# A change to a kernel

A Trainium2 kernel in Tile. Each change is traced through the code before it is run; then its result is given, and at the end why.

## The inputs

From the reference program:

~~~python
D_MODEL = 1024
BATCH = 1
SEQ = 256
DEPTH = 2
GRID_W = 64
CTX_LEN = 256
N_MOD = 9
D_FF = 2816
N_BRANCH = 4
BRANCH_WIDTH = D_MODEL // 2
GLA_HEADS = 4
GLA_DV = BRANCH_WIDTH // GLA_HEADS
GLA_DK = GLA_DV // 2
GLA_RANK = 16
GLA_NORMALIZER = 16.0
GLA_CHUNK = 64
SGU_GROUPS = 4
SGU_GC = BRANCH_WIDTH // SGU_GROUPS
SGU_CHUNK = 128
FNET_GROUPS = 4
FNET_GC = BRANCH_WIDTH // FNET_GROUPS
CONV_TAPS = 3
EPS = 1e-6
IN_SIZES = (GLA_HEADS * GLA_DK, GLA_HEADS * GLA_DK, BRANCH_WIDTH, BRANCH_WIDTH, 2 * GLA_RANK,
            BRANCH_WIDTH, BRANCH_WIDTH, BRANCH_WIDTH, BRANCH_WIDTH, BRANCH_WIDTH, BRANCH_WIDTH)
COL_Q = GLA_HEADS * GLA_DK
COL_K = 2 * GLA_HEADS * GLA_DK
COL_V = COL_K + BRANCH_WIDTH
COL_R = COL_V + BRANCH_WIDTH
COL_A = COL_R + 2 * GLA_RANK
IN_WIDTH = COL_A + 6 * BRANCH_WIDTH
kernel_name = 'hybrid_gla_sgu_fnet_conv_dit_block'
_drawn_inputs = setup_inputs
def setup_inputs(seed: int = 0) -> dict:
    key = jax.random.key(seed)
    ks = jax.random.split(key, 22)
    def nrm(k, shape, scale):
        return scale * jax.random.normal(k, shape, jnp.float32)
    return {
        'x': nrm(ks[0], (BATCH, SEQ, D_MODEL), 1.0),
        'c': nrm(ks[1], (BATCH, D_MODEL), 1.0),
        'ctx': nrm(ks[2], (BATCH, CTX_LEN, D_MODEL), 1.0),
        'c_ctx': nrm(ks[3], (D_MODEL,), 1.0),
        'w_ada': nrm(ks[4], (DEPTH, D_MODEL, N_MOD * D_MODEL), 0.5 * D_MODEL ** -0.5),
        'b_ada': nrm(ks[5], (DEPTH, N_MOD * D_MODEL), 0.02),
        'g_norm': 1.0 + nrm(ks[6], (DEPTH, 3, D_MODEL), 0.05),
        'w_ff1': nrm(ks[7], (DEPTH, 2, D_MODEL, D_FF), D_MODEL ** -0.5),
        'w_ff3': nrm(ks[8], (DEPTH, 2, D_MODEL, D_FF), D_MODEL ** -0.5),
        'w_ff2': nrm(ks[9], (DEPTH, 2, D_FF, D_MODEL), D_FF ** -0.5),
        'w_in': nrm(ks[10], (DEPTH, D_MODEL, IN_WIDTH), D_MODEL ** -0.5),
        'w_gla_a2': nrm(ks[11], (DEPTH, 2, GLA_RANK, GLA_HEADS * GLA_DK), GLA_RANK ** -0.5),
        'b_gla_a2': 2.0 + nrm(ks[12], (DEPTH, 2, GLA_HEADS * GLA_DK), 0.1),
        'g_gla_norm': 1.0 + nrm(ks[13], (DEPTH, GLA_HEADS, GLA_DV), 0.05),
        'w_sgu': nrm(ks[14], (DEPTH, SGU_GROUPS, SGU_CHUNK, SGU_CHUNK), 0.5 * SGU_CHUNK ** -0.5),
        'b_sgu': 1.0 + nrm(ks[15], (DEPTH, SGU_GROUPS, SGU_CHUNK), 0.1),
        'w_conv': nrm(ks[16], (DEPTH, CONV_TAPS, BRANCH_WIDTH), CONV_TAPS ** -0.5),
        'w_branch': nrm(ks[17], (DEPTH, N_BRANCH, BRANCH_WIDTH, D_MODEL), BRANCH_WIDTH ** -0.5),
        'w_gate': nrm(ks[18], (DEPTH, N_BRANCH, D_MODEL, D_MODEL), D_MODEL ** -0.5),
        'b_gate': nrm(ks[19], (DEPTH, N_BRANCH, D_MODEL), 0.02),
        'w_out': nrm(ks[20], (DEPTH, D_MODEL, D_MODEL), D_MODEL ** -0.5),
        'g_final': 1.0 + nrm(ks[21], (D_MODEL,), 0.05),
    }
def setup_inputs(seed=0):
    import zlib
    import numpy as np
    out = dict(_drawn_inputs(seed))
    spreads = {}
    factors = {'b_gla_a2': 53.184, 'g_gla_norm': 7.203, 'b_gate': 8.0, 'w_gla_a2': 8.0, 'b_sgu': 2.702}
    for name, (base, spread) in spreads.items():
        noise = np.random.default_rng([zlib.crc32(name.encode()), seed]).standard_normal(out[name].shape)
        drawn = base * np.exp(spread * noise) if base else spread * noise
        out[name] = jnp.asarray(drawn.astype(out[name].dtype))
    for name, factor in factors.items():
        out[name] = (out[name] * factor).astype(out[name].dtype)
    return out
~~~

## The kernel

This version passes the check below.

~~~python
from contextlib import ExitStack
import concourse.bass as bass
import concourse.tile as tile
from concourse import mybir
from concourse._compat import with_exitstack
F32 = mybir.dt.float32
F32R = mybir.dt.float32r
U8 = mybir.dt.uint8
AF = mybir.ActivationFunctionType
ALU = mybir.AluOpType
D = 1024
KT = 8
FT = 22
PARTS = [(0, 8), (8, 7), (15, 7)]
LAT = (0, 256)
CTX = (256, 256)
BOTH = (0, 512)
EPS = 1e-6
RING = 4
RAW = 3
EVERY = (30 * 512, 36 * 256)
ADA_TAGS = ["gx", "gy", "gf", "gq"]
class _Unit:
    def __init__(self, chunks, fn):
        self.chunks = chunks
        self.fn = fn
class _Program:
    CAP = {"w": RAW, "ada": 2, "ada0": 4}
    def __init__(self, nc, pool):
        self.nc, self.pool = nc, pool
        self.units = []
        self.side = []
        self.nada = 0
        self.wait = False
        self.work, self.every = 0, 0
    def add(self, chunks, fn):
        self.units.append(_Unit(chunks, fn))
    def fetch(self, spec):
        nc, pool = self.nc, self.pool
        kind, src = spec
        n = src.free_size()
        if kind == "w":
            raw = pool.tile([128, 1024], F32, tag="raw", name="raw", bufs=RAW)
        else:
            tag = ADA_TAGS[self.nada % len(ADA_TAGS)]
            self.nada += 1
            raw = pool.tile([128, 1024], F32, tag=tag, name="ada_raw")
        nc.sync.dma_start(out=raw[:, :n], in_=src)
        return raw, n
    def split(self, raw, n):
        nc, pool = self.nc, self.pool
        hi = pool.tile([128, 1024], F32R, tag="whi", name="whi", bufs=RING)
        lo = pool.tile([128, 1024], F32R, tag="wlo", name="wlo", bufs=RING)
        nc.scalar.copy(hi[:, :n], raw[:, :n])
        nc.vector.tensor_tensor(lo[:, :n], raw[:, :n], hi[:, :n].bitcast(F32), ALU.subtract)
        return hi, lo
    def tick(self, force=False):
        if not force and self.work < self.every:
            return
        self.work = 0
        while self.side:
            try:
                next(self.side[0])
                return
            except StopIteration:
                self.side.pop(0)
    def drain(self):
        while self.side:
            self.tick(True)
    def ahead(self, need=-1):
        while True:
            while self.nf < len(self.flat):
                uj, spec = self.flat[self.nf]
                kind = spec[0]
                if uj > need and self.fetched[kind] >= self.CAP[kind]:
                    break
                if kind == "w" and self.fetched[kind] >= RAW:
                    break
                self.fetched[kind] += 1
                self.raws.append(self.fetch(spec))
                self.nf += 1
            if self.ns >= self.nf:
                return
            uj, spec = self.flat[self.ns]
            kind = spec[0]
            if kind == "w":
                if self.held >= (1 if self.wait and uj > need else RING):
                    return
                self.held += 1
                self.fetched["w"] -= 1
                t = self.split(*self.raws[self.ns])
            else:
                t = self.raws[self.ns][0]
            self.raws[self.ns] = None
            self.got.setdefault(uj, []).append(t)
            self.ns += 1
    def release(self):
        self.held -= 1
        self.freed += 1
        self.ahead()
    def run(self):
        self.flat = [(ui, s) for ui, u in enumerate(self.units) for s in u.chunks]
        self.got, self.raws, self.nf, self.ns, self.held = {}, [], 0, 0, 0
        self.fetched = dict.fromkeys(self.CAP, 0)
        for ui, u in enumerate(self.units):
            self.ahead(ui)
            self.freed = 0
            u.fn(*self.got.pop(ui, []))
            for kind, _ in u.chunks[self.freed:]:
                if kind == "w":
                    self.held -= 1
                else:
                    self.fetched[kind] -= 1
@with_exitstack
def kernel_body(ctx: ExitStack, tc: tile.TileContext, I, out: bass.AP):
    nc = tc.nc
    V, S, G, T = nc.vector, nc.scalar, nc.gpsimd, nc.tensor
    cp = ctx.enter_context(tc.tile_pool(name="const", bufs=1))
    pool = ctx.enter_context(tc.tile_pool(name="work", bufs=1))
    ps = ctx.enter_context(tc.tile_pool(name="ps", bufs=1, space=bass.MemoryType.PSUM))
    dr = ctx.enter_context(tc.tile_pool(name="dr", bufs=1, space=bass.MemoryType.DRAM))
    P = _Program(nc, pool)
    def mm_ps(name="mm"):
        return ps.tile([128, 512], F32, tag="mm", name=name, bufs=5)
    def sm_ps(name="sm"):
        return ps.tile([128, 512], F32, tag="sm", name=name, bufs=3)
    def tmp(name="tmp"):
        return pool.tile([128, 512], F32, tag="tmp", name=name, bufs=5)
    def const(name, shape, eng=S):
        t = cp.tile(shape, F32, tag=name, name=name)
        eng.dma_start(out=t, in_=I[name])
        return t
    x = pool.tile([128, KT, 512], F32, tag="x", name="x")
    cvec = const("cvec", [128, KT, 2])
    ident = const("ident", [128, 128])
    gnorm = const("gnorm", [128, 6, KT])
    bada = const("bada", [128, 2, 72])
    ones = cp.tile([128, 128], F32, tag="ones", name="ones")
    V.memset(ones, 1.0)
    mhalf = cp.tile([128, 16], F32, tag="mhalf", name="mhalf")
    V.memset(mhalf, -0.5)
    cond = cp.tile([128, KT, 32], F32, tag="cond", name="cond")
    V.memset(cond, 0.0)
    S.activation(out=cond[:, :, 0:2], in_=cvec, func=AF.Silu)
    for s in range(2):
        S.dma_start(out=x[:, 4 * s:4 * s + 4, :], in_=I["xT"][:, 4 * s:4 * s + 4, :])
    K_ = {}
    def late_consts():
        K_["qscale"] = const("qscale", [128, 1], G)
        K_["bgla"] = const("bgla", [128, 2, 4], G)
        K_["ggla"] = const("ggla", [128, 2, 4], G)
        K_["bgate"] = const("bgate", [128, 2, 4, KT], G)
        K_["wconv"] = const("wconv", [128, 2, 3, 4], G)
        K_["gfin"] = const("gfin", [128, KT], G)
        maskf = pool.tile([128, 7, 128], F32, tag="gk", name="maskf")
        G.dma_start(out=maskf, in_=I["masks"])
        K_["masks"] = cp.tile([128, 7, 128], U8, tag="masks", name="masks")
        G.tensor_copy(K_["masks"], maskf)
        K_["cs128"] = const("cs128", [128, 256], G)
        K_["c256"] = const("c256", [128, 2, 256], G)
        K_["s256"] = const("s256", [128, 2, 256], G)
    mods = [cp.tile([128, 72, 2], F32, tag=f"mods{l}", name=f"mods{l}") for l in range(2)]
    ada = {}
    def finish_mod(l, m, ns):
        dst = mods[l][:, 8 * m:8 * m + 8, 0:ns]
        if m in (1, 4, 7):
            g = gnorm[:, 3 * l + m // 3, :]
            V.scalar_tensor_tensor(dst, dst, 1.0, g.unsqueeze(2).to_broadcast([128, KT, ns]), ALU.add, ALU.mult)
        elif m in (2, 8):
            V.tensor_scalar(dst, dst, 0.5, None, ALU.mult)
    def ada_first(m, kt):
        def fn(raw):
            if kt == 0:
                ada["ps"] = sm_ps("ada")
            acc = ada["ps"]
            for j in range(4):
                T.matmul(acc[32 * j:32 * j + 32, 0:256], lhsT=cond[:, kt, :],
                         rhs=raw[:, 256 * j:256 * j + 256], start=(kt == 0), stop=(kt == KT - 1))
            if kt == KT - 1:
                ev = tmp("ada_ev")[:, 0:256]
                S.copy(ev, acc[:, 0:256])
                tr = sm_ps("ada_t")
                for u in range(2):
                    T.transpose(tr[:, 128 * u:128 * u + 128], ev[:, 128 * u:128 * u + 128], ident)
                V.tensor_tensor(
                    mods[0][:, 8 * m:8 * m + 8, :].rearrange("p (j u) v -> p u j v", u=2),
                    tr[:, 0:256].rearrange("p (u j w) -> p u j w", u=2, j=4)[:, :, :, 0:2],
                    bada[:, 0, 8 * m:8 * m + 8].rearrange("p (j u) -> p u j", u=2).unsqueeze(3)
                    .to_broadcast([128, 2, 4, 2]),
                    ALU.add,
                )
                finish_mod(0, m, 2)
        return [("ada0", I["wada0"][kt * 128:(kt + 1) * 128, m * 1024:(m + 1) * 1024])], fn
    def load_cond():
        cb = pool.tile([128, 4, 1024], F32, tag="m", name="condb")
        nc.sync.dma_start(out=cb[:, 0:2, :], in_=I["condb"])
        ada["c"] = cb
    def silu_cond():
        cb = ada["c"]
        S.activation(out=cb[:, 0:2, :], in_=cb[:, 0:2, :], func=AF.Silu)
        ada["junk"] = pool.tile([128, 1024], F32, tag="ga", name="junk")
    def ada_unit(l, m, d):
        ns = 1 if l == 1 and m > 4 else 2
        def fn(raw):
            for st in range(ns):
                V.scalar_tensor_tensor(ada["junk"], raw, 1.0, ada["c"][:, st, :],
                                       ALU.mult, ALU.mult, accum_out=mods[l][:, 8 * m + d, st:st + 1])
            if d == KT - 1:
                dst = mods[l][:, 8 * m:8 * m + 8, 0:ns]
                V.tensor_tensor(dst, dst, bada[:, l, 8 * m:8 * m + 8].unsqueeze(2).to_broadcast([128, KT, ns]), ALU.add)
                finish_mod(l, m, ns)
        return [("ada", I["wadaT"][9 * l + m - 2, d])], fn
    def mod(l, m, d, st):
        return mods[l][:, 8 * m + d, st:st + 1]
    def w3(w, nk=KT):
        return w.rearrange("p (k c) -> p k c", c=128)
    def passes(acc, c, w, rhs, k0, nk, first, last, mode="all"):
        c0, cw = c
        hi, lo = w3(w[0]), w3(w[1])
        ops = []
        for k in range(nk):
            xh, xl = rhs(k)
            if mode in ("all", "hi"):
                ops.append((hi[:, k0 + k, :], xh))
            if mode in ("all", "lo"):
                ops.append((hi[:, k0 + k, :], xl))
            if mode in ("all", "hi"):
                ops.append((lo[:, k0 + k, :], xh))
        n = len(ops)
        for i, (a, b) in enumerate(ops):
            T.matmul(acc[:, c0:c0 + cw], lhsT=a, rhs=b[:, c0:c0 + cw],
                     start=bool(first and i == 0), stop=bool(last and i == n - 1))
            P.work += cw
            if i % 3 == 2:
                P.tick()
    st8 = {}
    def hsrc(k):
        return st8["hh"][:, k, :], st8["hl"][:, k, :]
    def split(dst_hi, dst_lo, src, c=BOTH):
        a, b = c[0], c[0] + c[1]
        S.copy(dst_hi[:, a:b], src[:, a:b])
        V.tensor_tensor(dst_lo[:, a:b], src[:, a:b], dst_hi[:, a:b].bitcast(F32), ALU.subtract)
    def gtile(name):
        return (pool.tile([128, 512], F32R, tag="ghi", name=name + "h", bufs=8),
                pool.tile([128, 512], F32R, tag="glo", name=name + "l", bufs=8))
    def new_sq():
        st8["sq"] = pool.tile([128, 512], F32, tag="sq", name="sq", bufs=1)
    def add_sq(d, c, eng=G):
        a, b = c[0], c[0] + c[1]
        x, sq = st8["x"], st8["sq"]
        if d == 0:
            S.activation(out=sq[:, a:b], in_=x[:, d, a:b], func=AF.Square)
            return
        t = tmp("sqt")
        S.activation(out=t[:, a:b], in_=x[:, d, a:b], func=AF.Square)
        (eng if d < KT - 1 else V).tensor_tensor(sq[:, a:b], sq[:, a:b], t[:, a:b], ALU.add)
    def new_h():
        st8["hh"] = pool.tile([128, KT, 512], F32R, tag="hh", name="hh", bufs=1)
        st8["hl"] = pool.tile([128, KT, 512], F32R, tag="hl", name="hl", bufs=1)
    class Norm:
        def __init__(self, l, m):
            self.l, self.m = l, m
            self.p, self.t, self.r, self.ready = {}, {}, None, set()
        def ms(self, c):
            c0 = c[0]
            p = self.p[c] = sm_ps("ms")
            for u in range(2):
                T.matmul(p[:, u:u + 1], lhsT=st8["sq"][:, c0 + 128 * u:c0 + 128 * u + 128],
                         rhs=ones[:, 0:1], start=True, stop=True)
            ms = self.r = pool.tile([128, 16], F32, tag="ms", name="ms", bufs=2)
            V.tensor_scalar(ms[:, 0:2], p[:, 0:2], 1.0 / D, EPS, ALU.mult, ALU.add)
            G.tensor_tensor(ms[:, 2:4], ms[:, 0:2], mhalf[:, 0:2], ALU.pow)
        def diag(self):
            ms = self.r
            dg = self.dg = tmp("dg")[:, 0:256].rearrange("p (u i) -> p u i", u=2)
            V.tensor_tensor(dg, ident.unsqueeze(1).to_broadcast([128, 2, 128]),
                            ms[:, 2:4].unsqueeze(2).to_broadcast([128, 2, 128]), ALU.mult)
        def bc(self, c):
            T.matmul(self.p[c][:, 256:512], lhsT=ones, rhs=self.dg.rearrange("p u i -> p (u i)"),
                     start=True, stop=True)
            return self.p[c][:, 256:512]
        def scaled(self, c):
            l, m, st = self.l, self.m, c[0] // 256
            a, b = c[0], c[0] + c[1]
            bc = self.bc(c)
            ts_ = self.t[c] = []
            for d in range(KT):
                if d % 2 == 0:
                    t2 = tmp("hn")
                t = t2[:, 256 * (d % 2):256 * (d % 2) + 256]
                V.scalar_tensor_tensor(t, st8["x"][:, d, a:b], mod(l, m + 1, d, st), bc, ALU.mult, ALU.mult)
                ts_.append(t)
        def high(self, c):
            l, m, st = self.l, self.m, c[0] // 256
            a, b = c[0], c[0] + c[1]
            if c not in self.t:
                self.scaled(c)
            self.ready.add(c)
            for d in range(KT):
                S.activation(out=st8["hh"][:, d, a:b], in_=self.t[c][d], func=AF.Identity,
                             bias=mod(l, m, d, st), scale=1.0)
        def low(self, c):
            l, m, st = self.l, self.m, c[0] // 256
            a, b = c[0], c[0] + c[1]
            for d in range(KT):
                t, hh = self.t[c][d], st8["hh"][:, d, a:b].bitcast(F32)
                if d % 2:
                    S.activation(out=t, in_=t, func=AF.Identity, bias=mod(l, m, d, st), scale=1.0)
                    G.tensor_tensor(st8["hl"][:, d, a:b], t, hh, ALU.subtract)
                else:
                    V.scalar_tensor_tensor(st8["hl"][:, d, a:b], t, mod(l, m, d, st), hh, ALU.add, ALU.subtract)
    def head_group(ws, accs, streams, done):
        N = st8["norm"]
        for c in streams:
            if c == LAT:
                if LAT not in N.ready:
                    if LAT not in N.t:
                        N.ms(LAT)
                        N.diag()
                    N.high(LAT)
                if CTX not in streams:
                    N.low(LAT)
            for i, (w, acc) in enumerate(zip(ws, accs)):
                passes(acc, c, w, hsrc, 0, KT, True, False, "hi")
                if c == LAT and CTX in streams:
                    if i == 0:
                        N.low(LAT)
                    elif i == 1:
                        N.ms(CTX)
                        N.diag()
                    elif i == 2:
                        N.high(CTX)
                        N.low(CTX)
            for i, (w, acc) in enumerate(zip(ws, accs)):
                passes(acc, c, w, hsrc, 0, KT, False, True, "lo")
                done(i, c)
                if c == streams[-1]:
                    P.release()
    def tail_group(ds_, ws, rhs, nk, streams, gate, after, nxt):
        N = st8["norm"] = nxt
        for c in streams:
            for i, (d, w) in enumerate(zip(ds_, ws)):
                p = mm_ps()
                passes(p, c, w, rhs, 0, nk, True, True)
                if c == CTX and i == 0:
                    new_h()
                    N.ms(LAT)
                residual(p, d, c, gate)
                add_sq(d, c)
                after(d, c)
                if c == CTX:
                    if i == 0:
                        N.diag()
                        P.release()
                    elif i == 1:
                        N.high(LAT)
                    else:
                        P.release()
                        P.release()
                elif c == streams[-1]:
                    P.release()
        if CTX not in streams:
            new_h()
    def residual(acc, d, c, gate):
        streams = [LAT, CTX] if c == BOTH else [c]
        x = st8["x"]
        for s in streams:
            a, b = s[0], s[0] + s[1]
            V.scalar_tensor_tensor(x[:, d, a:b], acc[:, a:b], gate(d, s[0] // 256), x[:, d, a:b],
                                   ALU.mult, ALU.add)
    def add_ffn(l, s, m, streams, after, weave, nxt):
        rng = BOTH if len(streams) == 2 else LAT
        a, b = rng[0], rng[0] + rng[1]
        gs = {}
        def gate(d, st):
            return mod(l, m + 2, d, st)
        def glu(f, p1, p3):
            sg = tmp("sg")
            S.activation(out=sg[:, a:b], in_=p1[:, a:b], func=AF.Silu)
            g = tmp("g")
            V.tensor_tensor(g[:, a:b], sg[:, a:b], p3[:, a:b], ALU.mult)
            gs[f] = gtile("g")
            split(*gs[f], g, rng)
        def w(name, f):
            return ("w", I[name][l, s, f])
        def head(*ws):
            accs = [mm_ps() for _ in ws]
            def done(i, c):
                if c == streams[-1] and i % 2:
                    glu(i // 2, accs[i - 1], accs[i])
            head_group(ws, accs, streams, done)
        def up(f):
            def fn(w1, w3_):
                p1, p3 = mm_ps(), mm_ps()
                passes(p1, rng, w1, hsrc, 0, KT, True, True)
                P.release()
                passes(p3, rng, w3_, hsrc, 0, KT, True, True)
                glu(f, p1, p3)
            return fn
        def down(d, f0, nf, last):
            def fn(w2):
                p = mm_ps()
                passes(p, rng, w2, lambda k: gs[f0 + k], 0, nf, True, True)
                residual(p, d, rng, gate)
                if last:
                    add_sq(d, rng)
                    after(d, rng)
            return fn
        def tail(ds_, f0, nf):
            def fn(*ws):
                tail_group(ds_, ws, lambda k: gs[f0 + k], nf, streams, gate, after, nxt)
            return fn
        for pi, (f0, nf) in enumerate(PARTS):
            fs = list(range(f0, f0 + nf))
            if pi == 0:
                P.add([w(n, f) for f in (0, 1) for n in ("w1", "w3")], head)
                if l == 0 and s == 0:
                    P.add([], late_consts)
                if l == 0:
                    P.add([], silu_cond)
                weave("up0")
                fs = fs[2:]
            for f in fs:
                P.add([w("w1", f), w("w3", f)], up(f))
                weave("up" if pi else "up0")
            lastp = pi == len(PARTS) - 1
            def w2c(d):
                return ("w", I["w2"][l, s, d][:, f0 * 128:(f0 + nf) * 128])
            nd = KT - 3 if lastp else KT
            for d in range(nd):
                if lastp and d == 0:
                    P.add([], lambda: new_sq())
                P.add([w2c(d)], down(d, f0, nf, lastp))
                weave("down")
            if lastp:
                P.add([w2c(d) for d in range(nd, KT)], tail(list(range(nd, KT)), f0, nf))
    def gla_stream(l, c, A, want_o):
        c0 = c[0]
        st = c0 // 256
        Wr, Wl, aT, a2, v = A["Wr"], A["Wl"], A["aT"], A["a2"], A["v"]
        X = pool.tile([128, 4, 256], F32, tag="gx", name="X")
        Y = pool.tile([128, 4, 256], F32, tag="gy", name="Y")
        F = pool.tile([128, 4, 256], F32, tag="gf", name="F")
        K = pool.tile([128, 4, 256], F32, tag="gk", name="K")
        tok = slice(c0, c0 + 256)
        lo_, hi_ = slice(0, 64), slice(64, 128)
        for hp in range(2):
            p = sm_ps("lg")
            for u in range(2):
                T.matmul(p[:, 256 * u:256 * u + 256], lhsT=a2[:, 2 * hp + u, :], rhs=aT[:, tok], start=True, stop=True)
            for u in range(2):
                h = 2 * hp + u
                S.activation(out=X[:, h, :], in_=p[:, 256 * u:256 * u + 256], func=AF.Abs,
                             bias=K_["bgla"][:, l, h:h + 1], scale=1.0)
                V.tensor_scalar(Y[:, h, :], p[:, 256 * u:256 * u + 256], K_["bgla"][:, l, h:h + 1], 0.0,
                                ALU.add, ALU.min)
        yield
        S.activation(out=X, in_=X, func=AF.Exp, scale=-1.0)
        yield
        S.activation(out=X, in_=X, func=AF.Ln, bias=1.0)
        V.tensor_tensor(Y, Y, X, ALU.subtract)
        yield
        S.activation(out=F, in_=Y, func=AF.Exp, scale=1.0 / 16.0)
        yield
        V.tensor_copy(X[lo_], F[lo_])
        G.memset(X[hi_], 1.0)
        G.memset(Y[lo_], 1.0)
        V.tensor_copy(Y[hi_], F[hi_])
        if want_o:
            Q = pool.tile([128, 4, 256], F32, tag="gq", name="Q")
            M = pool.tile([128, 2, 4, 128], F32, tag="ga", name="A")
            G.memset(K, 0.0)
            for u in range(2):
                p = sm_ps("dg")
                t = slice(c0 + 128 * u, c0 + 128 * u + 128)
                for h in range(4):
                    T.matmul(p[:, 128 * h:128 * h + 128], lhsT=Wl[:, h, t], rhs=Wr[:, h, t], start=True, stop=True)
                S.copy(M[:, u].rearrange("p h i -> p (h i)"), p)
        yield
        def blk(t, H):
            return t.rearrange("p h (n s i) -> p h n s i", s=2, i=H)
        for lev in range(7):
            H = 1 << lev
            NB = 256 // (2 * H)
            Xb, Yb, Fb = blk(X, H), blk(Y, H), blk(F, H)
            if want_o:
                Wrb, Wlb = blk(Wr[:, :, tok], H), blk(Wl[:, :, tok], H)
                Qb, Kb = blk(Q, H), blk(K, H)
                G.memset(Q, 0.0)
                V.tensor_tensor(Qb[lo_, :, :, 1], Wrb[lo_, :, :, 1], Xb[lo_, :, :, 1], ALU.mult)
                V.tensor_tensor(Qb[hi_, :, :, 0], Wlb[hi_, :, :, 0], Yb[hi_, :, :, 0], ALU.mult)
                G.tensor_tensor(Kb[lo_, :, :, 0], Wlb[lo_, :, :, 0], Yb[lo_, :, :, 0], ALU.mult)
                G.tensor_tensor(Kb[hi_, :, :, 1], Wrb[hi_, :, :, 1], Xb[hi_, :, :, 1], ALU.mult)
            def upd(dst, side, other):
                Fv = F.rearrange("p h (n s i) -> p (h n) s i", s=2, i=H)
                dv = dst.rearrange("p h (n s i) -> p (h n) s i", s=2, i=H)
                V.tensor_tensor(dv[:, :, side], dv[:, :, side],
                                Fv[:, :, other, H - 1:H].to_broadcast([128, 4 * NB, H]), ALU.mult)
            upd(X, 1, 0)
            upd(Y, 0, 1)
            Fv = F.rearrange("p h (n s i) -> p (h n) s i", s=2, i=H)
            V.tensor_tensor(Fv[:, :, 1, H - 1], Fv[:, :, 0, H - 1], Fv[:, :, 1, H - 1], ALU.mult)
            if want_o:
                yield
                for u in range(2):
                    p = sm_ps("lv")
                    t = slice(128 * u, 128 * u + 128)
                    for h in range(4):
                        T.matmul(p[:, 128 * h:128 * h + 128], lhsT=K[:, h, t], rhs=Q[:, h, t], start=True, stop=True)
                    V.copy_predicated(M[:, u], K_["masks"][:, lev, :].unsqueeze(1).to_broadcast([128, 4, 128]),
                                      p.rearrange("p (h i) -> p h i", h=4))
            yield
        if want_o:
            V.tensor_tensor(Q[lo_], Wr[lo_, :, tok], X[lo_], ALU.mult)
            V.tensor_tensor(Q[hi_], Wl[hi_, :, tok], Y[hi_], ALU.mult)
        G.tensor_tensor(K[lo_], Wl[lo_, :, tok], Y[lo_], ALU.mult)
        G.tensor_tensor(K[hi_], Wr[hi_, :, tok], X[hi_], ALU.mult)
        yield
        def tot(u, rows):
            return F[rows, :, 128 * u + 127:128 * u + 128].to_broadcast([64, 4, 128])
        def state(name):
            return pool.tile([128, 4, 128], F32, tag="S", name=name, bufs=3)
        us = []
        Xf, Yf = X.rearrange("p h t -> p (h t)"), Y.rearrange("p h t -> p (h t)")
        for u in range(2):
            p = sm_ps("kt")
            for h in range(4):
                T.transpose(p[:, 128 * h:128 * h + 128], K[:, h, 128 * u:128 * u + 128], ident)
            kn = Xf[:, 512 * u:512 * u + 512]
            S.copy(kn, p)
            us.append(kn)
        yield
        pu = []
        for u in range(2):
            p = sm_ps("u")
            for h in range(4):
                T.matmul(p[:, 128 * h:128 * h + 128], lhsT=us[u][:, 128 * h:128 * h + 128],
                         rhs=v[:, 2 * st + u, 128 * h:128 * h + 128], start=True, stop=True)
            pu.append(p.rearrange("p (h e) -> p h e", h=4))
        if st == 1:
            S0, S1 = state("S0"), state("S1")
            G.memset(S0[lo_], 0.0)
            G.memset(S1[hi_], 0.0)
            V.tensor_copy(S1[lo_], pu[0][lo_])
            V.tensor_copy(S0[hi_], pu[1][hi_])
            tf = Yf[:, 0:512].rearrange("p (h e) -> p h e", h=4)
            V.tensor_tensor(tf[lo_], S1[lo_], tot(1, lo_), ALU.mult)
            V.tensor_tensor(tf[hi_], S0[hi_], tot(0, hi_), ALU.mult)
            fin = state("Sf")
            V.tensor_tensor(fin[lo_], tf[lo_], pu[1][lo_], ALU.add)
            V.tensor_tensor(fin[hi_], tf[hi_], pu[0][hi_], ALU.add)
            A["fin"] = fin
        else:
            fin = A["fin"]
            S0, S1 = state("S0"), state("S1")
            V.tensor_copy(S0[lo_], fin[lo_])
            V.tensor_copy(S1[hi_], fin[hi_])
            tf = Yf[:, 0:512].rearrange("p (h e) -> p h e", h=4)
            V.tensor_tensor(tf[lo_], fin[lo_], tot(0, lo_), ALU.mult)
            V.tensor_tensor(tf[hi_], fin[hi_], tot(1, hi_), ALU.mult)
            V.tensor_tensor(S1[lo_], tf[lo_], pu[0][lo_], ALU.add)
            V.tensor_tensor(S0[hi_], tf[hi_], pu[1][hi_], ALU.add)
        if not want_o:
            return
        yield
        for u, Su in ((0, S0), (1, S1)):
            p = sm_ps("o")
            for h in range(4):
                hs = slice(128 * h, 128 * h + 128)
                T.matmul(p[:, hs], lhsT=M[:, u, h, :], rhs=v[:, 2 * st + u, hs], start=True, stop=False)
                T.matmul(p[:, hs], lhsT=Q[:, h, 128 * u:128 * u + 128], rhs=Su[:, h, :], start=False, stop=True)
            sq = Yf[:, 512 * u:512 * u + 512]
            S.activation(out=sq, in_=p, func=AF.Square)
            ms = pool.tile([128, 16], F32, tag="ms", name="oms", bufs=2)
            V.tensor_reduce(ms[:, 0:4], sq.rearrange("p (h e) -> p h e", h=4), mybir.AxisListType.X, ALU.add)
            V.tensor_scalar(ms[:, 4:8], ms[:, 0:4], 1.0 / 128, EPS, ALU.mult, ALU.add)
            G.tensor_tensor(ms[:, 8:12], ms[:, 4:8], mhalf[:, 0:4], ALU.pow)
            V.tensor_tensor(Wr[:, :, c0 + 128 * u:c0 + 128 * u + 128], p.rearrange("p (h e) -> p h e", h=4),
                            ms[:, 8:12].unsqueeze(2).to_broadcast([128, 4, 128]), ALU.mult)
            yield
    def gla_all(l, A, want_ctx):
        yield from gla_stream(l, CTX, A, want_ctx)
        yield
        yield from gla_stream(l, LAT, A, True)
    def add_mixer(l, both, after, nxt):
        rng = BOTH if both else LAT
        a, b = rng[0], rng[0] + rng[1]
        ntt = rng[1] // 128
        streams = [LAT, CTX]
        A = {}
        br = {}
        def wT(i):
            return ("w", I["winT"][l, i])
        def evac_qk(acc, h, c):
            s = slice(c[0], c[0] + c[1])
            S.activation(out=A["Wr"][:, h, s], in_=acc[:, s], func=AF.Identity, scale=K_["qscale"][:, 0:1])
            V.tensor_copy(A["Wl"][0:64, h, s], acc[64:128, s])
            V.tensor_scalar(A["Wl"][64:128, h, s], acc[0:64, s], 0.125, None, ALU.mult)
        def head(*ws):
            accs = [mm_ps() for _ in ws]
            def done(i, c):
                if c == CTX:
                    if i == 0:
                        W = pool.tile([128, KT, 512], F32, tag="x", name="W")
                        A["Wr"], A["Wl"] = W[:, 0:4, :], W[:, 4:8, :]
                    evac_qk(accs[i], i, BOTH)
            head_group(ws, accs, streams, done)
        P.add([wT(h) for h in range(4)], head)
        def proj_a(w):
            p = mm_ps()
            passes(p, BOTH, w, hsrc, 0, KT, True, True)
            A["aT"] = pool.tile([128, 512], F32, tag="sq", name="aT", bufs=1)
            S.copy(A["aT"], p)
            A["a2"] = a2 = pool.tile([128, 4, 128], F32, tag="a2", name="a2")
            S.dma_start(out=a2, in_=I["a2"][l])
            A["wsgu"] = pool.tile([128, 4, 128], F32, tag="wsgu", name="wsgu")
            S.dma_start(out=A["wsgu"], in_=I["wsgu"][l])
            A["bsgu"] = pool.tile([128, 4, 128], F32, tag="bsgu", name="bsgu")
            S.dma_start(out=A["bsgu"], in_=I["bsgu"][l])
        P.add([wT(4)], proj_a)
        def natural(dst_key, tag, shape, which, ch, nt, done, each=None):
            def fn(wa, wb):
                if ch == 0:
                    A[dst_key] = pool.tile(shape, F32, tag=tag, name=dst_key)
                dst = A[dst_key]
                for tt in range(nt):
                    p = mm_ps()
                    ops = []
                    for k in range(KT):
                        w = wa if k < 4 else wb
                        wh = w[0].rearrange("p (k c) -> p k c", c=256)[:, k % 4, :]
                        wl = w[1].rearrange("p (k c) -> p k c", c=256)[:, k % 4, :]
                        ts_ = slice(128 * tt, 128 * tt + 128)
                        xh, xl = st8["hh"][:, k, ts_], st8["hl"][:, k, ts_]
                        ops += [(xh, wh), (xh, wl), (xl, wh)]
                    for i, (x_, w_) in enumerate(ops):
                        T.matmul(p[:, 0:256], lhsT=x_, rhs=w_, start=(i == 0), stop=(i == len(ops) - 1))
                        P.work += 256
                        if i % 3 == 2:
                            P.tick()
                    S.copy(dst[:, tt, 256 * ch:256 * ch + 256], p[:, 0:256])
                    if each:
                        each(ch, tt)
                done()
            return [("w", I["winN"][l, which, ch, kh]) for kh in range(2)], fn
        def start_gla():
            P.work, P.every = 0, EVERY[l]
            P.side.append(gla_all(l, A, both))
        P.add(*natural("v", "v", [128, 4, 512], 0, 0, 4, lambda: None))
        P.add(*natural("v", "v", [128, 4, 512], 0, 1, 4, start_gla))
        def stats(ch, tt):
            if ch == 0 and tt == 0:
                A["bst"] = pool.tile([128, 16, 6], F32, tag="bst", name="bst")
                A["bag"] = pool.tile([128, 16, 2], F32, tag="bag", name="bag")
            for g in (2 * ch, 2 * ch + 1):
                i = 4 * tt + g
                V.bn_stats(A["bst"][:, i, :], A["z"][:, tt, 128 * g:128 * g + 128])
                V.bn_aggr(A["bag"][:, i, :], A["bst"][:, i, :])
        def spread():
            n = 4 * ntt
            A["rs"] = pool.tile([128, 16], F32, tag="lnr", name="lnr")
            V.tensor_scalar(A["rs"][:, 0:n], A["bag"][:, 0:n, 1], EPS, None, ALU.add)
            G.tensor_tensor(A["rs"][:, 0:n], A["rs"][:, 0:n], mhalf[:, 0:n], ALU.pow)
        def whiten(g):
            for tt in range(ntt):
                i = 4 * tt + g
                zs = A["z"][:, tt, 128 * g:128 * g + 128]
                V.tensor_scalar(zs, zs, A["bag"][:, i, 0:1], A["rs"][:, i:i + 1], ALU.subtract, ALU.mult)
        P.add(*natural("z", "m", [128, 4, 1024], 1, 0, ntt, lambda: None, stats))
        P.add(*natural("z", "m", [128, 4, 1024], 1, 1, ntt, spread, stats))
        def proj_su(g):
            def fn(w):
                p = mm_ps()
                passes(p, rng, w, hsrc, 0, KT, True, True)
                if g < 2:
                    four2(g + 2)
                if g == 0:
                    four1(3)
                q = sm_ps("sgu")
                for tt in range(ntt):
                    T.matmul(q[:, 128 * tt:128 * tt + 128], lhsT=A["z"][:, tt, 128 * g:128 * g + 128],
                             rhs=A["wsgu"][:, g, :], start=True, stop=True)
                t = tmp("sgu")
                V.tensor_tensor(t[:, a:b].rearrange("p (n i) -> p n i", i=128),
                                q[:, a:b].rearrange("p (n i) -> p n i", i=128),
                                A["bsgu"][:, g, :].unsqueeze(1).to_broadcast([128, ntt, 128]), ALU.add)
                V.tensor_tensor(t[:, a:b], t[:, a:b], p[:, a:b], ALU.mult)
                br[1, g] = gtile("b")
                split(*br[1, g], t, rng)
            return fn
        four = {}
        def four1(g):
            pts = []
            for s in range(ntt // 2):
                q = sm_ps("f1")
                for u in range(2):
                    T.matmul(q[:, 256 * u:256 * u + 256],
                             lhsT=four[g][:, 256 * s + 128 * u:256 * s + 128 * u + 128],
                             rhs=K_["cs128"], start=True, stop=True)
                pt = tmp("f1")
                S.copy(pt, q)
                pts.append(pt)
            four[g] = pts
        def four2(g):
            br[2, g] = bh, bl = gtile("b")
            q = sm_ps("f2")
            for s in range(ntt // 2):
                for u in range(2):
                    T.matmul(q[:, 256 * s:256 * s + 256], lhsT=four[g][s][:, 256 * u:256 * u + 128],
                             rhs=K_["c256"][:, u, :], start=(u == 0), stop=False)
                    T.matmul(q[:, 256 * s:256 * s + 256], lhsT=four[g][s][:, 256 * u + 128:256 * u + 256],
                             rhs=K_["s256"][:, u, :], start=False, stop=(u == 1))
            split(bh, bl, q, rng)
        def proj_fn(g):
            def fn(w):
                p = mm_ps()
                passes(p, rng, w, hsrc, 0, KT, True, True)
                f = four[g] = tmp("f")
                S.copy(f[:, a:b], p[:, a:b])
                if g > 1:
                    four2(g - 2)
                if g > 0:
                    four1(g - 1)
                whiten(g)
            return fn
        for g in range(4):
            P.add([wT(13 + g)], proj_fn(g))
        for g in range(4):
            P.add([wT(9 + g)], proj_su(g))
        def proj_conv(t_):
            def fn(wc, wx, wb):
                pc = mm_ps()
                passes(pc, rng, wc, hsrc, 0, KT, True, True)
                cc = tmp("cc")
                S.copy(cc[:, a:b], pc[:, a:b])
                P.release()
                px = mm_ps()
                passes(px, rng, wx, hsrc, 0, KT, True, True)
                P.release()
                z = tmp("z")
                V.tensor_tensor(z[:, a:b], cc[:, a:b], px[:, a:b], ALU.mult)
                y = tmp("y")
                def tap(i):
                    return K_["wconv"][:, l, i, t_:t_ + 1]
                V.tensor_scalar(y[:, a:b], z[:, a:b], tap(1), None, ALU.mult)
                rows = [(z[:, 0:256].rearrange("p (r w) -> p r w", w=64), y[:, 0:256].rearrange("p (r w) -> p r w", w=64), 64)]
                if both:
                    rows.append((z[:, 256:512].unsqueeze(1), y[:, 256:512].unsqueeze(1), 256))
                for zr, yr, n in rows:
                    V.scalar_tensor_tensor(yr[:, :, 1:n], zr[:, :, 0:n - 1], tap(0), yr[:, :, 1:n], ALU.mult, ALU.add)
                    V.scalar_tensor_tensor(yr[:, :, 0:n - 1], zr[:, :, 1:n], tap(2), yr[:, :, 0:n - 1], ALU.mult, ALU.add)
                pb = mm_ps()
                passes(pb, rng, wb, hsrc, 0, KT, True, True)
                V.tensor_tensor(y[:, a:b], y[:, a:b], pb[:, a:b], ALU.mult)
                br[3, t_] = gtile("b")
                split(*br[3, t_], y, rng)
            return fn
        def term(k, dp, first, last):
            def fn(wg0, wg1, wb):
                if first and dp == 0:
                    A["m"] = pool.tile([128, KT, 512], F32, tag="m", name="m")
                m = A["m"]
                sg = []
                for u, wg in ((0, wg0), (1, wg1)):
                    p = mm_ps()
                    passes(p, rng, wg, hsrc, 0, KT, True, True)
                    t = tmp("sig")
                    S.activation(out=t[:, a:b], in_=p[:, a:b], func=AF.Sigmoid,
                                 bias=K_["bgate"][:, l, k, 2 * dp + u:2 * dp + u + 1], scale=1.0)
                    sg.append(t)
                    P.release()
                for u in range(2):
                    d = 2 * dp + u
                    p = mm_ps()
                    passes(p, rng, wb, lambda kk: br[k, kk], 4 * u, 4, True, True)
                    if first:
                        V.tensor_tensor(m[:, d, a:b], sg[u][:, a:b], p[:, a:b], ALU.mult)
                        continue
                    V.tensor_tensor(sg[u][:, a:b], sg[u][:, a:b], p[:, a:b], ALU.mult)
                    if last:
                        V.tensor_tensor(m[:, d, a:b], m[:, d, a:b], sg[u][:, a:b], ALU.add)
                        if d < 4:
                            A["mh", d] = gtile("m")
                        else:
                            if d == 4:
                                A["mhi"] = pool.tile([128, 4, 512], F32R, tag="v", name="mhi")
                                A["mlo0"] = pool.tile([128, 2, 512], F32R, tag="gk", name="mlo0")
                                A["mlo1"] = pool.tile([128, 2, 512], F32R, tag="ga", name="mlo1")
                            A["mh", d] = (A["mhi"][:, d - 4, :], A["mlo0" if d < 6 else "mlo1"][:, d % 2, :])
                        split(*A["mh", d], m[:, d, :], rng)
                    else:
                        G.tensor_tensor(m[:, d, a:b], m[:, d, a:b], sg[u][:, a:b], ALU.add)
            return fn
        def add_terms(k, first=False, last=False):
            for dp in range(4):
                P.add([("w", I["wgate"][l, k, 2 * dp]), ("w", I["wgate"][l, k, 2 * dp + 1]),
                       ("w", I["wbranch"][l, k, dp])], term(k, dp, first, last))
        add_terms(1, first=True)
        for t_ in range(4):
            P.add([wT(21 + t_), wT(25 + t_), wT(17 + t_)], proj_conv(t_))
        add_terms(2)
        def proj_r(h):
            def fn(w):
                if h == 0:
                    P.drain()
                p = mm_ps()
                passes(p, rng, w, hsrc, 0, KT, True, True)
                q = sm_ps("oT")
                for tt in range(ntt):
                    T.transpose(q[:, 128 * tt:128 * tt + 128], A["Wr"][:, h, 128 * tt:128 * tt + 128], ident)
                t = tmp("rs")
                S.activation(out=t[:, a:b], in_=p[:, a:b], func=AF.Sigmoid)
                V.scalar_tensor_tensor(t[:, a:b], p[:, a:b], K_["ggla"][:, l, h:h + 1], t[:, a:b], ALU.mult, ALU.mult)
                V.tensor_tensor(t[:, a:b], t[:, a:b], q[:, a:b], ALU.mult)
                br[0, h] = gtile("b")
                split(*br[0, h], t, rng)
                if h == 3:
                    x = pool.tile([128, KT, 512], F32, tag="x", name="x")
                    st8["x"] = x
                    for d in range(KT):
                        S.dma_start(out=x[:, d, a:b], in_=st8["xd"][:, d, a:b])
            return fn
        add_terms(3)
        for h in range(4):
            P.add([wT(5 + h)], proj_r(h))
        add_terms(0, last=True)
        def gate(d, st):
            return mod(l, 5, d, st)
        def msrc(k):
            return A["mh", k]
        def wout(*ds_):
            def fn(*ws):
                ps_ = [mm_ps() for _ in ds_]
                for k0, nk in ((0, 6), (6, 2)) if len(ds_) > 1 else ((0, KT),):
                    for w, p in zip(ws, ps_):
                        passes(p, rng, w, lambda k: msrc(k0 + k), k0, nk, k0 == 0, k0 + nk == KT)
                for d, p in zip(ds_, ps_):
                    residual(p, d, rng, gate)
                    add_sq(d, rng)
                    after(d, rng)
            return fn
        def wout_tail(ds_):
            def fn(*ws):
                tail_group(ds_, ws, msrc, KT, [LAT, CTX] if both else [LAT], gate, after, nxt)
            return fn
        P.add([], new_sq)
        if l == 0:
            P.add([], load_cond)
        P.add([("w", I["wout"][l, d]) for d in range(2)], wout(0, 1))
        for d in range(2, 5):
            P.add([("w", I["wout"][l, d])], wout(d))
        P.add([("w", I["wout"][l, d]) for d in range(5, 8)], wout_tail([5, 6, 7]))
    st8["x"] = x
    ada_list = [(l, m, d) for l in range(2) for m in range(9) for d in range(KT) if l or m > 1]
    pos = [0]
    quota = [0]
    def weave(kind):
        n = {"up0": 2, "up": 1, "down": 1}[kind]
        for _ in range(n):
            if pos[0] < quota[0]:
                P.add(*ada_unit(*ada_list[pos[0]]))
                pos[0] += 1
    def nothing(*_):
        pass
    def spill(d, c):
        a, b = c[0], c[0] + c[1]
        S.dma_start(out=st8["xd"][:, d, a:b], in_=st8["x"][:, d, a:b])
    def new_spill():
        st8["xd"] = dr.tile([128, KT, 512], F32, tag="xd", name="xd")
    def first():
        P.wait = True
        new_sq()
        for d in range(KT):
            add_sq(d, BOTH, V)
        st8["norm"] = Norm(0, 0)
        new_h()
    def first_norm():
        N = st8["norm"]
        N.ms(LAT)
        N.diag()
        N.scaled(LAT)
    P.add([], first)
    for m in (1, 0):
        for kt in range(KT):
            P.add(*ada_first(m, kt))
        if m:
            P.add([], first_norm)
    def started():
        st8["norm"].high(LAT)
        P.wait = False
        load_cond()
    P.add([], started)
    QUOTA = [[48, 80], [128, 128]]
    for l in range(2):
        both = l == 0
        P.add([], new_spill)
        quota[0] = QUOTA[l][0]
        add_ffn(l, 0, 0, [LAT, CTX], spill, weave, Norm(l, 3))
        assert pos[0] == quota[0], pos
        add_mixer(l, both, nothing, Norm(l, 6))
        quota[0] = QUOTA[l][1]
        add_ffn(l, 1, 6, [LAT, CTX] if both else [LAT], nothing, weave, Norm(1, 0))
        assert pos[0] == quota[0], pos
    def final():
        N = st8["norm"]
        N.ms(LAT)
        N.diag()
        bc = N.bc(LAT)
        x = st8["x"]
        for d in range(KT):
            t = tmp("y")
            V.scalar_tensor_tensor(t[:, 0:256], x[:, d, 0:256], K_["gfin"][:, d:d + 1], bc, ALU.mult, ALU.mult)
            (nc.sync if d % 2 else S).dma_start(out=out[d], in_=t[:, 0:256])
    P.add([], final)
    P.run()
def _layout(inp):
    import numpy as np
    f = {k: np.asarray(v) for k, v in inp.items()}
    C = np.ascontiguousarray
    def ktiles(w):
        K, N = w.shape[-2:]
        lead = w.shape[:-2]
        w = w.reshape(lead + (K // 128, 128, N // 128, 128))
        n = len(lead)
        w = w.transpose(tuple(range(n)) + (n + 2, n + 1, n, n + 3))
        return C(w.reshape(lead + (N // 128, 128, K)))
    def chans(v):
        v = v.reshape(v.shape[:-1] + (-1, 128))
        return C(np.moveaxis(v, -1, 0))
    o = {}
    xT = np.concatenate([f["x"][0].T, f["ctx"][0].T], axis=1)
    o["xT"] = C(xT.reshape(8, 128, 512).transpose(1, 0, 2))
    o["cvec"] = C(np.stack([f["c"][0], f["c_ctx"]], -1).reshape(8, 128, 2).transpose(1, 0, 2))
    o["gnorm"] = C(chans(f["g_norm"]).reshape(128, 6, 8))
    o["bada"] = chans(f["b_ada"])
    o["gfin"] = chans(f["g_final"])
    o["wada0"] = C(f["w_ada"][0, :, 0:2048])
    o["wadaT"] = C(np.concatenate([f["w_ada"][0, :, 2048:], f["w_ada"][1]], axis=1).T.reshape(16, 8, 128, 1024))
    o["condb"] = C(np.broadcast_to(np.stack([f["c"][0], f["c_ctx"]])[None], (128, 2, 1024)))
    o["w1"], o["w3"], o["w2"] = ktiles(f["w_ff1"]), ktiles(f["w_ff3"]), ktiles(f["w_ff2"])
    w = f["w_in"]
    cut = np.cumsum([0, 256, 256, 512, 512, 32, 512, 512, 512, 512, 512, 512])
    q, k, v, r, a, su, sv, fn, cb, cc, cx = [w[:, :, cut[i]:cut[i + 1]] for i in range(11)]
    qk = np.concatenate([q.reshape(2, 1024, 4, 64), k.reshape(2, 1024, 4, 64)], axis=-1).reshape(2, 1024, 512)
    apad = np.concatenate([a, np.zeros((2, 1024, 96), np.float32)], axis=-1)
    o["winT"] = ktiles(np.concatenate([qk, apad, r, su, fn, cb, cc, cx], axis=-1))
    wn = np.stack([v, sv], axis=1).reshape(2, 2, 2, 4, 128, 2, 256)
    o["winN"] = C(wn.transpose(0, 1, 5, 2, 4, 3, 6).reshape(2, 2, 2, 2, 128, 1024))
    a2 = f["w_gla_a2"].reshape(2, 2, 16, 4, 64)
    blk = np.zeros((2, 128, 4, 128), np.float32)
    blk[:, 0:16, :, 0:64] = a2[:, 0]
    blk[:, 16:32, :, 64:128] = a2[:, 1]
    o["a2"] = blk
    b2 = f["b_gla_a2"].reshape(2, 2, 4, 64)
    o["bgla"] = C(b2.transpose(1, 3, 0, 2).reshape(128, 2, 4))
    o["ggla"] = C(f["g_gla_norm"].transpose(2, 0, 1))
    o["wsgu"] = C(f["w_sgu"].transpose(0, 3, 1, 2))
    o["bsgu"] = C(np.broadcast_to(f["b_sgu"][:, None], (2, 128, 4, 128)))
    o["wconv"] = chans(f["w_conv"])
    wb = ktiles(f["w_branch"])
    o["wbranch"] = C(wb.reshape(2, 4, 4, 2, 128, 512).transpose(0, 1, 2, 4, 3, 5).reshape(2, 4, 4, 128, 1024))
    o["wgate"] = ktiles(f["w_gate"])
    o["bgate"] = chans(f["b_gate"])
    o["wout"] = ktiles(f["w_out"])
    o["ident"] = np.eye(128, dtype=np.float32)
    o["qscale"] = C(np.repeat(np.float32([0.125, 1.0]), 64)[:, None])
    i = np.arange(128)
    mk = [((i[:, None] >> (l + 1)) == (i[None] >> (l + 1))) & ((i[:, None] >> l) != (i[None] >> l)) for l in range(7)]
    o["masks"] = C(np.stack(mk, 1).astype(np.float32))
    t = 2 * np.pi * np.outer(i, i) / 128
    nrm = 1 / np.sqrt(32768.0)
    o["cs128"] = C((np.concatenate([np.cos(t), np.sin(t)], 1) * nrm).astype(np.float32))
    j = np.arange(256)
    t = 2 * np.pi * ((np.outer(j, j)) % 256) / 256
    o["c256"] = C(np.cos(t).reshape(2, 128, 256).transpose(1, 0, 2).astype(np.float32))
    o["s256"] = C((-np.sin(t)).reshape(2, 128, 256).transpose(1, 0, 2).astype(np.float32))
    return o
def kernel(**inputs):
    import numpy as _np
    import concourse.bacc as _bacc
    from concourse.bass_utils import run_bass_kernel_spmd as _run
    nc = _bacc.Bacc("TRN2", target_bir_lowering=False, num_devices=1)
    lay = _layout(inputs)
    arrays, I = {}, {}
    for name, a in lay.items():
        a = _np.ascontiguousarray(a)
        arrays[f"in_{name}_dram"] = a
        I[name] = nc.dram_tensor(f"in_{name}_dram", a.shape, mybir.dt.from_np(a.dtype), kind="ExternalInput").ap()
    out = nc.dram_tensor("out_0_dram", (KT, 128, 256), F32, kind="ExternalOutput").ap()
    with tile.TileContext(nc) as tc:
        with tc.manual_schedule():
            kernel_body(tc, I, out)
    r = _run(nc, [arrays], core_ids=[0])
    y = r.results[0]["out_0_dram"]
    return _np.ascontiguousarray(y.reshape(1024, 256).T)[None]
~~~

## The check

Each version is built for the chip and then run in the instruction-level simulator with its race detector on. The run must end, and the outputs must be finite and agree with the reference within bounds. A version can fail by a data race, a semaphore race, a deadlock, NaN or inf, wrong values, a read of memory that it has not written, or a refusal by the build. The simulator fills memory that was never written with NaN and refuses most reads of bytes that still belong to an earlier tile. Tile gives a tile its slot at its first write; tiles of one tag take their slots in the order in which the code first writes them, while other ready work may be reordered; a deadlock over slots is found when the kernel is built. The race detector takes semaphore waits and drains, with what follows from them, as order. Queue order serves between TensorE's matmuls and transposes, except in the row-tile case below; on another engine it does not order a compute instruction's write after an earlier compute instruction's read, whatever the distance. It also counts as data races, when nothing orders them, two engines on one PSUM bank and 32-partition quadrant, reads included; two matmuls from different row tiles of one tiling mode into one bank and quadrant; and two Pool instructions in which different Q7 cores both read or both write the same 16 partitions, the cores being counted from each operand's start partition. A wait on an engine's compute instruction covers its earlier compute instructions. Most reads of SBUF or PSUM bytes last written under another tensor's name are refused, padding included.

## Change 1, to the kernel above

~~~diff
--- before.py
+++ after.py
@@ -323,10 +323,9 @@
             for i, (w, acc) in enumerate(zip(ws, accs)):
                 passes(acc, c, w, hsrc, 0, KT, True, False, "hi")
                 if c == LAT and CTX in streams:
-                    if i == 0:
+                    if i == 1:
+                        N.ms(CTX)
                         N.low(LAT)
-                    elif i == 1:
-                        N.ms(CTX)
                         N.diag()
                     elif i == 2:
                         N.high(CTX)
@@ -418,11 +417,11 @@
                     P.add([], late_consts)
                 if l == 0:
                     P.add([], silu_cond)
-                weave("up0")
+                weave("head")
                 fs = fs[2:]
             for f in fs:
                 P.add([w("w1", f), w("w3", f)], up(f))
-                weave("up" if pi else "up0")
+                weave("up0" if pi == 0 else "up")
             lastp = pi == len(PARTS) - 1
             def w2c(d):
                 return ("w", I["w2"][l, s, d][:, f0 * 128:(f0 + nf) * 128])
@@ -431,7 +430,8 @@
                 if lastp and d == 0:
                     P.add([], lambda: new_sq())
                 P.add([w2c(d)], down(d, f0, nf, lastp))
-                weave("down")
+                if pi == 0:
+                    weave("down")
             if lastp:
                 P.add([w2c(d) for d in range(nd, KT)], tail(list(range(nd, KT)), f0, nf))
     def gla_stream(l, c, A, want_o):
@@ -855,8 +855,7 @@
     pos = [0]
     quota = [0]
     def weave(kind):
-        n = {"up0": 2, "up": 1, "down": 1}[kind]
-        for _ in range(n):
+        for _ in range(WEAVE[quota[0]][kind]):
             if pos[0] < quota[0]:
                 P.add(*ada_unit(*ada_list[pos[0]]))
                 pos[0] += 1
@@ -890,6 +889,8 @@
         P.wait = False
         load_cond()
     P.add([], started)
+    WEAVE = {48: dict(head=2, up0=2, up=2, down=1), 80: dict(head=0, up0=1, up=2, down=0),
+             128: dict(head=1, up0=2, up=2, down=1)}
     QUOTA = [[48, 80], [128, 128]]
     for l in range(2):
         both = l == 0
~~~

### Trace

1. The diff, hunk by hunk.
   - `head_group`: with both streams, `N.low(LAT)` moves from after accumulator 0 to after accumulator 1, behind `N.ms(CTX)` and ahead of `N.diag()`. It touches tags `tmp`, `sm`, `ms` and tile `hl`.
   - The weave after the head becomes kind "head"; the weave after each `up` is written differently but keeps its kinds.
   - `weave("down")` runs only in part 0.
   - `weave` takes its count from `WEAVE[quota[0]][kind]`.
   - A new dict `WEAVE` has keys 48, 80 and 128. Together the last four hunks decide when `ada_unit` writes the columns of `mods[l]`.

2. Does the later `N.low(LAT)` leave `hl` unwritten for a reader? The "hi" passes pick only `hi[...] @ xh` and `lo[...] @ xh`, so none of them reads `hl`. The first `xl` use is `passes(..., "lo")`, in the second loop, after all four trips of the first. Heads with both streams have four weights, so i = 1 is reached. This closes on the second loop's position.

3. Can the new order run out of `tmp` slots? `N.scaled(LAT)` holds four `t2` tiles out of five. Between trips 0 and 1 nothing takes a `tmp`, because in the head `glu` is called only from `done`. `N.ms(CTX)` writes one `sm` tile and one `ms` tile. `low` works in the four held tiles, and then `N.diag()` takes the fifth for `dg`. At i = 2, `scaled(CTX)` first evaluates `bc`, which reads `dg`, and only then takes new `t2` slots, whose old tiles have already been read by `low`.
   Each wait points back in program order. `self.r` is the CTX tile when `diag` reads it, and `low` does not use `self.r`. No fault here.

4. Names: `WEAVE` is assigned in `kernel_body` before the first call of `add_ffn`, so the closure finds it. `quota[0]` takes 48, 80, 128, 128, all of which are keys, and each entry holds the four kinds head, up0, up and down.

5. Do the counts meet `assert pos[0] == quota[0]`? Per FFN there is 1 head, 6 `up0` (f = 2..7), 8 `down` weaves in part 0, and 7 + 7 `up`.
   - l=0, s=0: 0 + 2 + 12 = 14, downs give 22, part 1 gives 36, part 2 would give 50 and is capped at 48. Equal.
   - l=0, s=1: 48 + 0 + 6 = 54, downs add 0, part 1 gives 68, part 2 would give 82 and is capped at 80. Equal.
   - l=1, s=0: from 80, head 82, up0 94, downs 102, part 1 116, part 2 capped at 128. Equal.
   - l=1, s=1: already 128, nothing added. Equal.
   The asserts hold, but they count only totals at the end of an FFN, not when each modulation is complete.

6. Which list index belongs to which modulation? `ada_list` starts with l = 0, m = 2..8, eight entries each: m=2 is 0..7, m=3 is 8..15, m=4 is 16..23, m=5 is 24..31, m=6 is 32..39, m=7 is 40..47, m=8 is 48..55. Layer 1 follows: m=0 56..63, m=1 64..71, m=2 72..79, m=3 80..87, up to m=8 at 120..127. The bias add and `finish_mod` happen only in the unit with d = 7.

7. First FFN, l=0, s=0, m=0: the gate is `mod(l, m + 2, d, st)`, so m=2, indices 0..7. The first `down` comes after pos = 14, so the gate is complete. `Norm(0, 3)` needs m=3 and 4, up to index 23; its `high(LAT)` runs in the tail, at pos 48. The mixer's gate m=5 and `Norm(0, 6)` (m=6, 7) need up to 47, complete at 48. Closed.

8. Second FFN, l=0, s=1, m=6: the gate is `mod(0, 8, d, st)`, indices 48..55. Does part 0 finish them before its first `down`?
   - After the head: `WEAVE[80]["head"]` = 0, pos = 48.
   - After `up(2)`: index 48, which is (0,8,0); pos = 49.
   - After `up(4)`: index 50, (0,8,2); pos = 51.
   - After `up(7)`: index 53, (0,8,5); pos = 54.
   Then the `down` units d = 0..7 of part 0 are added with `WEAVE[80]["down"]` = 0. Indices 54 and 55, (0,8,6) and (0,8,7), enter `P.units` only after the first `up` of part 1. With the old counts the head and six ups gave 14 units, so pos was 62 before the first `down`.

9. What do those downs read? Part 0 is not last, yet `down` still calls `residual(p, d, rng, gate)`, whose scalar operand is `mods[0][:, 64 + d, st:st+1]`.
   For d = 0..5, the columns hold raw dot products from `accum_out`: no `bada`, no factor 0.5. These are finite but wrong gates.
   For d = 6, column 70 is read. Who writes it? `ada_first` writes columns 0..15 of `mods[0]`; units 0..47 write 16..63; units 48..53 write 64..69; `finish_mod` and the bias add touch only the group of their own m. Nothing has written column 70 or 71. `mods0` is a `cp` tile under its own tag with no memset, so no earlier value stands there either.

10. Could the program order be repaired by `ahead` or by scheduling? `ahead` only issues fetches and splits early; `u.fn` is called strictly in unit order. The write of column 70 is traced after its read in `down(6)`, so Tile sees a write after a read and keeps it behind. The read cannot receive the later value.

11. Remaining places. `Norm(1, 0)` at the tail of l=0, s=1 needs indices to 71, and 80 are done by then. The l=1, s=0 gate m=2 ends at index 79, complete. `Norm(1, 3)` needs 95 at its tail, with pos 128. Part 1 and part 2 downs of l=0, s=1 see a complete m=8, since two units follow the first `up`. The `m` tag holding `condb` is next taken by mixer 1's `z`, after all units. No further fault.

12. Weighing: the head reorder is sound and the asserts pass, so the build should complete. On every schedule, part 0 of the second FFN of layer 0 uses an unfinished gate. The values for d = 0..5 are merely wrong and raise nothing when read. `down(6)` then reads column 70 of `mods0`, never written, which the simulator holds as NaN; this is met long before the output comparison. The forecast is a read of unwritten memory, with NaN as its visible form and wrong values only behind it.

Verdict before the run: it reads memory that it has not written, or goes out of bounds (chance of passing: 2 in 100).

### Result

The version read memory that it had not written, or went out of bounds.

~~~text
RuntimeError: Attempt to read data for sbuf tensor mods0_86 (id: 14) accessed memory that's uninitialized
~~~

## Trying a fix

Step 9 found this fault: tensor `mods0_86` in the message is the `mods0` tile, whose unwritten column 70 is read by `down(6)`. The suffix 86 and id 14 name the tensor, not a column. Unit 55 must precede the first part 0 `down`.

~~~diff
--- before.py
+++ after.py
@@ -890,5 +890,5 @@
         load_cond()
     P.add([], started)
-    WEAVE = {48: dict(head=2, up0=2, up=2, down=1), 80: dict(head=0, up0=1, up=2, down=0),
+    WEAVE = {48: dict(head=2, up0=2, up=2, down=1), 80: dict(head=2, up0=1, up=2, down=0),
              128: dict(head=1, up0=2, up=2, down=1)}
     QUOTA = [[48, 80], [128, 128]]
~~~

Head 2 plus six `up0` take `pos` from 48 to 56, so units 48..55, with the bias and `finish_mod`, precede the first `down`. Part 1 then reaches 70 and part 2 is capped at 80, so the assert holds. `silu_cond` still precedes both new units, whose fetch tags rotate as before. The remaining risk is a fault in the moved `N.low(LAT)` that the first one hid, which the traced slots make unlikely. Chance of passing: 93 in 100.

The patched version passed the check.

The run confirms that listing units 48 to 55 before the first part 0 `down` passes the check; the patched version was not run on a chip. The patch cures the fault. It gives up `head=0` for the second FFN of layer 0 and keeps `up0=1`. By the counts, `up0=2` with `head=0` would do as well, at position 60.

## Why change 1 failed

The rule comes from the code: `P.run` calls each `u.fn` in list order, and Tile takes dependences from that order. The finishing unit of a modulation, which adds `bada` and calls `finish_mod`, must therefore be listed before the first reader of its gate. Before the change, two units after the head and after each part 0 up protected the second FFN. A chip would be harmed too: by the code it would add residuals with leftover or unfinished gates (not run).

The trace in hindsight. Step 8 decided it, by placing entries 54 and 55 after the part-0 downs, and step 9 found the unwritten column.

Step 5 is false at "from 80, head 82, up0 94, downs 102, part 1 116": `head=1` gives 81, 93, 101, 115. Part 2 would then reach 129 and is still capped at 128, so the assert conclusion stands.

Step 12 is false at "NaN as its visible form": the message shows the read itself refused as uninitialized.

The result settles that the build completes, and so that the asserts hold. The patched version's pass also clears the reordered `head_group` in the simulator. The trace named the unfinished gates for d = 0 to 5 as a further fault; by the counts the patched version does not have it.

To carry over. When a change retunes how many producer units are interleaved before consumers, compute the position at the first consumer of each group, including that group's finishing unit; an assert on the total at the end does not check it.
